# A change to a kernel

A Trainium2 kernel in raw Bass. Each change is traced through the code before it is run; then its result is given, and at the end why.

## The inputs

From the reference program:

~~~python
D_MODEL = 1024
BATCH = 1
SEQ = 256
DEPTH = 2
NSA_HEADS = 8
NSA_KV_GROUPS = 2
NSA_HPG = NSA_HEADS // NSA_KV_GROUPS
NSA_HEAD_DIM = 64
NSA_WIDTH = NSA_HEADS * NSA_HEAD_DIM
NSA_KV_WIDTH = NSA_KV_GROUPS * NSA_HEAD_DIM
NSA_N_KV = 6
CMP_BLOCK = 32
CMP_STRIDE = 16
SEL_BLOCK = 64
SEL_TOP_N = 16
WINDOW = 512
NSA_QBLOCK = 64
POOL_WINDOWS = (2, 4, 8, 16)
POOL_GROUPS = len(POOL_WINDOWS)
POOL_WIDTH = D_MODEL - NSA_WIDTH
POOL_GROUP_DIM = POOL_WIDTH // POOL_GROUPS
A_IN = NSA_WIDTH + NSA_N_KV * NSA_KV_WIDTH + 3 * NSA_HEADS + POOL_WIDTH
GLA_HEADS = 4
GLA_KEY_WIDTH = D_MODEL // 2
GLA_VAL_WIDTH = D_MODEL
GLA_DK = GLA_KEY_WIDTH // GLA_HEADS
GLA_DV = GLA_VAL_WIDTH // GLA_HEADS
GLA_GATE_RANK = 16
GLA_TAU = 16.0
GLA_CHUNK = 64
C_IN = 2 * GLA_KEY_WIDTH + 2 * GLA_VAL_WIDTH + GLA_GATE_RANK
D_FF = 4 * D_MODEL
N_EVEN = (DEPTH + 1) // 2
N_ODD = DEPTH // 2
ALPHA = (2 * DEPTH) ** 0.25
BETA = (8 * DEPTH) ** -0.25
LN_EPS = 1e-5
MASK_VALUE = -1e30
DEPTH_2 = 1
def setup_inputs(seed=0):
    out = dict(first_inputs(seed))
    for name, value in second_inputs(seed + 1).items():
        if name != "x":
            out[name + "_2"] = value
    return out
def setup_inputs(seed=0):
    import zlib
    import numpy as np
    out = dict(_drawn_inputs(seed))
    spreads = {}
    factors = {'a_cmp_pos': 8.0,
     'a_cmp_b1': 21.903,
     'c_gate_b': 5.487,
     'dn_norm_g_2': 2.846,
     'sgu_ln_g_2': 6.026,
     'sgu_ln_b_2': 37.303,
     'spatial_b_2': 2.9,
     'router_group_b_2': 6.204,
     'router_expert_b_2': 32.968,
     'ln2_b_2': 2.858}
    for name, (base, spread) in spreads.items():
        noise = np.random.default_rng([zlib.crc32(name.encode()), seed]).standard_normal(out[name].shape)
        drawn = base * np.exp(spread * noise) if base else spread * noise
        out[name] = __import__('jax').numpy.asarray(drawn.astype(out[name].dtype))
    for name, factor in factors.items():
        out[name] = (out[name] * factor).astype(out[name].dtype)
    return out
~~~

## The kernel

This version passes the check below. Parts that the changes do not touch are left out, as marked.

~~~python
from contextlib import ExitStack
import concourse.bass as bass
from concourse import mybir
ALU = mybir.AluOpType
ACT = mybir.ActivationFunctionType
AX = mybir.AxisListType
F32 = mybir.dt.float32
BF16 = mybir.dt.bfloat16
F32R = mybir.dt.float32r
P = 128
T = 256
TT = T // P
D = 1024
KT = D // P
# ... lines 15 to 17 left out
RING = 3
# ... lines 19 to 35 left out
def build(nc, A, out):
    def bc(ap, shape):
        return ap.broadcast_to(shape)
    with ExitStack() as ctx:
# ... lines 40 to 42 left out
        def S(name):
            if name not in sems:
                sems[name] = ctx.enter_context(nc.semaphore(name))
            return sems[name]
# ... lines 47 to 180 left out
        s_y = carve(0, 8, T)
        u_u, u_v = carve(DB, TT, D), carve(13324, TT, D)
        u_w, u_wT = carve(DB + 2048, 8, P), carve(DB + 3072, 8, P)
        s_abT = carve(11276, T)
        xs_hi, xs_lo = (expert[:, o:o + KT * 3 * P].rearrange("p (k n) -> p k n", k=KT) for o in (0, 3072))
        e_y = [(x_hi[:].rearrange("p (t h) n -> p t h n", t=TT)[:, i].rearrange("p h n -> p (h n)"),
                x_lo[:].rearrange("p (t h) n -> p t h n", t=TT)[:, i].rearrange("p h n -> p (h n)")) for i in range(TT)]
        e_y += [(expert[:, o:o + D], expert[:, o + D:o + 2 * D]) for o in (6144, 8192, 10240)]
        e_P = expert[:, 8192:9472].rearrange("p (t n) -> p t n", t=TT)
        e_xT = carve(10240, KT, T)
        e_lT = carve(14864, P, p=20)
        e_PT = expert[:, 12288:13568].rearrange("p (s n) -> p s n", s=SLOT_TILES)
        e_cl = expert[:, 13568:13584].rearrange("p (t a e) -> p t a e", t=TT, a=2)
        e_sg, e_h = carve(13584, 2, T), carve(14096, 2, T)
        e_lg = carve(14608, TT, 20)
        e_sm = carve(14656, 16, TT, 4)
        e_el = carve(14784, TT, 16)
        e_c = carve(14816, SLOT_TILES, PER_GROUP)
        e_of = carve(14836, 4, GROUPS)
        r_hi, r_lo = ((expert[:, 6144 + i * D:6144 + (i + 1) * D], o[:, KT // 2:].rearrange("p k n -> p (k n)")) for i, o in enumerate((o_hi, o_lo)))
        e_hi, e_lo = (t[:, 0:TT] for t in (o_hi, o_lo))
        def by_k(ap):
            return ap.rearrange("p (k q) -> p k q", k=KT)
        chunks = []
        def cols(pre, src, c0, n, first=0):
            for i in range(n):
                c = c0 + W * i
                chunks.append(((pre, first + i), [((0, P), src[:, c:c + W].rearrange("(k p) n -> p k n", p=P), (KT, W))]))
        def paired(pre, src, c0, n, first=0):
            for i in range(n):
                c, r = c0 + 2 * W * (i // 2), D // 2 * (i % 2)
                chunks.append(((pre, first + i), [((0, P), src[r:r + D // 2, c:c + 2 * W].rearrange("(k p) n -> p k n", p=P), (KT // 2, 2 * W))]))
        def rowsof(pre, src, r0, n, first=0):
            for i in range(n):
                r = r0 + W * i
                chunks.append(((pre, first + i), [((0, P), src[r:r + W, :].rearrange("(k p) n -> p k n", p=P), (2, D))]))
        aw = A["a_w_in"][0]
        cols("aq", aw, 0, 1)
        cols("acmp", aw, 512, 1)
        cols("aq", aw, 256, 1, 1)
        cols("au", aw, 1304, 2)
        chunks.append(("cmp_w1", [(v, A["a_cmp_w1"][0, v].rearrange("(k p) n -> p k n", p=P), (16, 64)) for v in range(2)]))
        for name, c in (("ak", 768), ("av", 768 + P)):
            chunks.append((name, [(a, aw[:, c + W * a:c + W * a + P].rearrange("(k p) n -> p k n", p=P), (KT, P)) for a in range(2)]))
        wo = A["a_w_out"][0]
        for i in range(2):
            chunks.append((("aout", i), [((64 * g, 64), wo[256 * g + 128 * i:256 * g + 128 * i + 128, :].rearrange("(k p) n -> p k n", p=64), (2, D))
                                         for g in range(2)]))
        rowsof("aout", wo, 512, 2, 2)
        def mlp_stream(l):
            w1, w2 = A["mlp_w1"][l], A["mlp_w2"][l]
            for c in range(NFF):
                cols(f"f{l}w1", w1, W * c, 1, c)
                if 0 < c < NFF - 1:
                    rowsof(f"f{l}w2", w2, W * (c - 1), 1, c - 1)
            rowsof(f"f{l}w2", w2, W * (NFF - 2), 2, NFF - 2)
        mlp_stream(0)
        cwi = A["c_w_in"][0]
        paired("gv", cwi, 1024, 2)
        cols("gq", cwi, 0, 2)
        cols("gk", cwi, 512, 2)
        paired("gv", cwi, 1024 + 2 * W, 2, 2)
        cols("gr", cwi, 2048, 4)
        rowsof("gout", A["c_w_out"][0], 0, 4)
        mlp_stream(1)
        wi = A["w_in_2"][0]
        UV = 3072 + 1024 + 16
        paired("uv", wi, UV + 1024, 2, 4)
        for hb in range(2):
            for i in range(3):
                paired(("q", "k", "v")[i], wi, D * i + 512 * hb, 2, 2 * hb)
            if hb == 0:
                paired("z", wi, 3072, 4)
                paired("gd", wi, UV + 2048, 4)
            else:
                paired("gs", wi, UV + 3072, 4)
                paired("uv", wi, UV + 1024 + 2 * W, 2, 6)
        paired("uv", wi, UV, 4)
        paired("yd", A["w_dn_out_2"][0], 0, 4)
        paired("yg", A["w_sgu_out_2"][0], 0, 4)
# ... lines 261 to 267 stand in the diff
        chunks.append((("ed", NEXP - 1), [("down", (NEXP - 1, 0), (2, D))]))
        def place(largest, g):
            i = (g - largest) % GROUPS
            return i + 1 if i else 0
        def tiles_of(e):
            return (0, 1) if e < PER_GROUP else (e // PER_GROUP + 1,)
        def slot_x(x_, xs, s):
            return x_[:, :, s * P:(s + 1) * P] if s < TT else xs[:, :, (s - TT) * P:(s - TT + 1) * P]
        last_of = [PER_GROUP * (i + 1) - 1 for i in range(GROUPS - 1)] + [NEXP - 2]
        def parity(e, s):
            return s if s < TT else e % 2
        def h_count(e, s):
            return sum(len(tiles_of(i)) for i in range(e)) + (s == 1) + 1
        def y_bank(s, half):
            return 4 + 2 * (s if s < TT else s % 2) + half
        def out_bank(t, half):
            return ((6, 7), (0, 2))[t][half]
        index = {name: n for n, (name, _) in enumerate(chunks)}
        split = [name for name, _ in chunks if name != "cmp_w1"]
        part = {name: m for m, name in enumerate(split)}
        first_expert = [name[0] for name, _ in chunks].index("gu")
        slots = [n % RING for n in range(first_expert)]
        order = [(first_expert + i) % RING for i in range(RING)] + [RING]
        slots += [order[i % (RING + 1)] for i in range(len(chunks) - first_expert)]
        held = {}
        before = []
        for n, slot in enumerate(slots):
            before.append(held.get(slot))
            held[slot] = n
        def ring_at(n):
# ... lines 298 to 304 stand in the diff
            return t[:, n, :].rearrange("p (k n) -> p k n", k=KT)
        def rowview(t, n):
            return t[:, n, :].rearrange("p (k n) -> p k n", k=2)
        def arrived(eng, name):
            s, v = landed[name]
            eng.wait_ge(S(f"weights{s}"), v)
        use, used = {}, [0] * 8
        cmp_used = []
        reached = [0]
        pieces_for = {}
        filled, filled_by = [], {}
        def claim(pe, name, bank):
            n = used[bank]
            used[bank] += 1
            use[name] = bank, n
            if n:
                pe.wait_ge(S(f"evac{bank}"), n)
            return PS[:, bank, :]
        def close(ins, name, chunk=None):
            bank, n = use[name]
            ins.then_inc(S(f"full{bank}"), 1)
            pieces_for[name] = reached[0]
            filled_by[name] = len(filled)
            if chunk is not None:
                release[chunk] = f"full{bank}", n + 1
        def full(eng, name):
            bank, n = use[name]
            eng.wait_ge(S(f"full{bank}"), n + 1)
            return PS[:, bank, :]
        def evacuated(ins, name):
            ins.then_inc(S(f"evac{use[name][0]}"), 1)
        def read_out(eng, name):
            bank, n = use[name]
            eng.wait_ge(S(f"evac{bank}"), n + 1)
        turn = [0]
        def nxt(lo=0, hi=8):
            turn[0] += 1
            return lo + turn[0] % (hi - lo)
        block = ctx.enter_context(nc.Block())
        @block.tensor
        def _(pe):
            passed = [0]
            mm = nc.tensor.matmul
            def flat(ap):
                return ap.rearrange("p a b -> p (a b)")
            def spent(ins, chunk):
                passed[0] += 1
                ins.then_inc(S("w_spent"), 1)
                release[chunk] = "w_spent", passed[0]
            def take(chunk):
                m = part[chunk]
                reached[0] = m + 1
                pe.wait_ge(S("pieces_split"), m + 1)
                return m % PARTS
            def take_high(chunk):
                m = part[chunk]
                reached[0] = m + 1
                pe.wait_ge(S("hi_split"), m + 1)
                return m % PARTS
            def take_low(chunk):
                pe.wait_ge(S("pieces_split"), part[chunk] + 1)
            def high_products(out, w, x, token, first):
                for i in range(2):
                    a, b = (x[i], w) if token else (w, x[i])
                    mm(out, a, b, start=first and i == 0, stop=False, skip_group_check=True)
            def low_product(out, w, x, token, last):
                a, b = (x[0], w) if token else (w, x[0])
                return mm(out, a, b, start=False, stop=last, skip_group_check=True)
            def products(out, a_hi, a_lo, b_hi, b_lo, first, last):
                mm(out, a_hi, b_hi, start=first, stop=False, skip_group_check=True)
                mm(out, a_hi, b_lo, start=False, stop=False, skip_group_check=True)
                return mm(out, a_lo, b_hi, start=False, stop=last, skip_group_check=True)
            def by_feature(chunk, a_hi=x_hi, a_lo=x_lo, lo=0, hi=8, ready=None):
                n = take_high(chunk)
                wh, wl = colview(w_hi, n), colview(w_lo, n)
                ps = claim(pe, chunk, nxt(lo, hi))
                for m in range(2):
                    for k in range(KT):
                        if m == 0 and k % 2 == 0 and ready is not None:
                            read_out(pe, ready[k // 2])
# ... lines 385 to 406 left out
            def very_first(chunk, lo, ready):
# ... lines 408 to 410 left out
                for half in range(2):
                    ks = range(KT // 2 * half, KT // 2 * (half + 1))
                    pe.wait_ge(S("hi_split" if half else "first_hi"), 1)
                    for x_ in (x_hi, x_lo):
                        for m in range(2):
                            for k in ks:
# ... lines 417 to 424 left out
                    for m in range(2):
                        for k in ks:
# ... lines 427 to 599 left out
            def row_products(n, k0, t, half, first, last):
                wh, wl = rowview(w_hi, n), rowview(w_lo, n)
                for k in range(2):
                    c, b = slice(t * P, (t + 1) * P), slice(half * BANK, (half + 1) * BANK)
                    ins = products(PS[:, 2 * t + half, :], o_hi[:, k0 + k, c], o_lo[:, k0 + k, c], wh[:, k, b], wl[:, k, b],
                                   first and k == 0, last and k == 1)
                return ins
            def by_rows(chunk, k0, pre, first):
                n = take_high(chunk)
                wh, wl = rowview(w_hi, n), rowview(w_lo, n)
                for low in range(2):
                    if low:
                        take_low(chunk)
                    for t in range(TT):
                        for half in range(2):
                            if first and not low:
                                claim(pe, (pre, t, half), 2 * t + half)
                            for k in range(2):
                                c, b, out = slice(t * P, (t + 1) * P), slice(half * BANK, (half + 1) * BANK), PS[:, 2 * t + half, :]
                                if low:
                                    ins = low_product(out, wl[:, k, b], (o_hi[:, k0 + k, c],), True, False)
                                else:
                                    high_products(out, wh[:, k, b], (o_hi[:, k0 + k, c], o_lo[:, k0 + k, c]), True, first and k == 0)
                spent(ins, chunk)
            def last_rows(chunks, k0, pre, ready, ln=None, then=None):
                n = [0, 0]
                for i in range(2):
                    pe.wait_ge(S(ready[i][0]), ready[i][1])
                    n[i] = take(chunks[i])
                    for half in range(2):
                        ins = row_products(n[i], k0 + 2 * i, 0, half, False, i == 1)
                        if i == 1:
                            close(ins, (pre, 0, half))
                for half in range(2):
                    for i in range(2):
# ... lines 635 to 638 left out
                        ins = row_products(n[i], k0 + 2 * i, 1, half, False, i == 1)
# ... lines 640 to 724 left out
            def gathered(out, r, k, slots, first):
                for t in range(TT):
                    ins = mm(out, r[t][:, k * P:(k + 1) * P], e_P[:, t, slots], start=first and t == 0, stop=t == TT - 1, skip_group_check=True)
                return ins
            def gate_up(e, half):
                if e == 0:
                    n = part[("gu", half)] % PARTS
                    pe.wait_ge(S("first_high"), half + 1)
                else:
                    n = take_high(("gu", 2 * e + half))
# ... lines 735 to 738 left out
                elif half == 0:
                    todo = [(low, s, ks) for ks in ((0, 1), (2, 3)) for low in range(2) for s in tiles]
                else:
                    todo = [(0, s, ks) for ks in ((0, 1), (2, 3)) for s in tiles] + [(1, s, range(4)) for s in tiles]
                for low, s, ks in todo:
                    if low:
                        ps = PS[:, use[("gu", e, s)][0], :]
                        if s == tiles[0]:
                            if 3 in ks:
                                take_low(("gu", 2 * e + half))
                            else:
                                pe.wait_ge(S("first_low"), 1)
                    else:
                        ps = PS[:, use[("gu", e, s)][0], :] if half or 0 not in ks else claim(pe, ("gu", e, s), parity(e, s) + 2 * (e == 1))
                        if e == 0 and s == tiles[0] and 2 in ks:
                            take_high(("gu", half))
                    ps = ps.rearrange("p (u n) -> p u n", u=2)
                    xh, xl = slot_x(x_hi, xs_hi, s), slot_x(x_lo, xs_lo, s)
                    for k in ks:
# ... lines 758 to 765 left out
                    if low and half:
                        close(ins, ("gu", e, s), ("gu", 2 * e + 1) if s == tiles[-1] else None)
                    elif low and s == tiles[-1] and 3 in ks:
                        spent(ins, ("gu", 2 * e))
# ... lines 770 to 781 left out
            def hidden_spread(e, s):
                read_out(pe, ("gu", e, s))
# ... lines 784 to 794 left out
            def hidden_turned(e):
                for s in tiles_of(e):
                    read_out(pe, ("gu", e, s))
# ... lines 798 to 1030 left out
            for j in range(2):
                ps = claim(pe, ("gu", j), nxt())
                for h in (2 * j, 2 * j + 1):
                    ins = mm(ps[:, (h - 2 * j) * T:(h - 2 * j + 1) * T], c_k2[:, h, :], c_v[:, 0, h * T:(h + 1) * T], start=True, stop=True)
                close(ins, ("gu", j))
# ... lines 1036 to 1038 left out
            for j in range(2):
                read_out(pe, ("gu", j))
# ... lines 1041 to 1069 left out
            def norm_sums(what, hb, j, count, squares, bank=None):
                pe.wait_ge(S(squares), count * hb + j + 1)
# ... lines 1072 to 1347 left out
        def _(ve):
# ... lines 1349 to 1393 left out
            def low_half(l, t, b):
# ... lines 1395 to 1399 left out
                ks, ts = slice(4 * b, 4 * b + 4), slice(t * P, (t + 1) * P)
                v.tensor_tensor(x_lo[:, ks, ts], n_v[:, ks, ts], x_hi[:, ks, ts].bitcast(F32), ALU.subtract).then_inc(S("x_split"), 1)
            def affine_half(l, t, b):
                ps = bank((f"nT{l}", t, b, 1), 0 if t else 1)
                ks, ts = slice(4 * b + 2, 4 * b + 4), slice(t * P, (t + 1) * P)
# ... lines 1405 to 1408 left out
                if (t, b) != (0, 1):
                    read_out(ve, (f"nT{l}", t, b, 1))
                    v.tensor_copy(x_hi[:, ks, ts], n_v[:, ks, ts]).then_inc(S("x_hi_vector"), 1)
# ... lines 1412 to 1642 left out
            for j in range(2):
                ps = bank(("gu", j))
                evacuated(v.tensor_copy(flat(c_S[:, 2 * j:2 * j + 2]), ps), ("gu", j))
# ... lines 1646 to 1831 left out
            for i in range(4):
# ... lines 1833 to 1838 left out
                if i % 2:
                    for j in (i - 1, i):
                        ps = bank(("yT", j)).rearrange("p (k t) -> p k t", k=4)
                        ve.wait_ge(S("y_hi"), j + 1)
                        ks, ts = slice(4 * (j // 2), 4 * (j // 2) + 4), slice(j % 2 * P, (j % 2 + 1) * P)
                        evacuated(v.tensor_tensor(o_lo[:, ks, ts], ps, o_hi[:, ks, ts].bitcast(F32), ALU.subtract), ("yT", j))
# ... lines 1845 to 1915 left out
            def placed(slots):
                for t in range(TT):
                    ins = v.tensor_scalar(e_P[:, t, slots], slot_no[:, slots], sm(4)[:, t, 0:1], None, ALU.is_equal)
# ... lines 1919 to 1924 left out
            def low_half(h):
                m = part[("gu", 0)]
                lo, w, r = (x.rearrange("p (u k n) -> p u k n", u=2, n=W)[:, :, 2 * h:2 * h + 2]
                            for x in (w_lo[:, m % PARTS], w_hi[:, m % PARTS], ring_at(index[("gu", 0)])))
# ... lines 1929 to 1943 left out
            split_ahead(part[("gu", 1)] + 1, 0)
# ... lines 1945 to 1953 left out
            split_ahead(part[("gu", 2)] + 1, 0)
# ... lines 1955 to 1958 left out
            def hidden(e):
                for s in tiles_of(e):
                    ps = bank(("gu", e, s), PARTS - 1 if e else 1)
                    ve.wait_ge(S("expert_silu"), h_count(e, s))
                    evacuated(v.scalar_tensor_tensor(e_h[:, parity(e, s)], ps[:, W:], e_c[:, s, e % PER_GROUP:e % PER_GROUP + 1],
                                                     e_sg[:, parity(e, s)], ALU.mult, ALU.mult), ("gu", e, s))
# ... lines 1965 to 1977 left out
            def rest_low(ks):
                for k in ks:
# ... lines 1980 to 1998 left out
        def _(act):
# ... lines 2000 to 2309 left out
                if hb == 0:
                    for i in range(4):
                        read(("z", i))
                        z = flat(s_z[:, 2 * i:2 * i + 2])
                        a(z, z, ACT.Silu).then_inc(S("z_gate"), 1)
                for t in range(TT):
                    copy(("ot", hb, t), s_o[:, :, t * P:(t + 1) * P], lambda ps: ps.rearrange("p (h t) -> p h t", h=4))
                    keep_filled(("ot", hb, t))
                if hb == 0:
                    keep_filled(("q", 2))
                else:
                    keep_filled(("uv", 0))
            delta_norm(1)
            split_ahead(pieces_for[("uv", 0)], PARTS)
            for i in range(4):
                read(("uv", 4 + i))
                g = u_v[:, i % 2, i // 2 * BANK:(i // 2 + 1) * BANK]
                a(g, g, ACT.Gelu).then_inc(S("v_gelu"), 1)
            def u_half(i):
                copy(("uv", i), u_u[:, i % 2, i // 2 * BANK:(i // 2 + 1) * BANK], func=ACT.Gelu)
            u_half(0)
            split_ahead(pieces_for[("uv", 1)], PARTS)
            a(cst[:, 3:4], cst[:, 0:1], ACT.Sqrt)
            for t in range(TT):
                deviation(t)
            n_norm[0] += 1
            for i in range(4):
                read(("gd", i))
                g = flat(s_gd[:, 2 * i:2 * i + 2])
                a(g, g, ACT.Sigmoid).then_inc(S("gd_gate"), 1)
            split_ahead(pieces_for[("uv", 2)], PARTS)
            for i in range(4):
                read(("gs", i))
                g = flat(s_gs[:, 2 * i:2 * i + 2])
                a(g, g, ACT.Sigmoid).then_inc(S("gs_gate"), 1)
            for i in (1, 2, 3):
                u_half(i)
            for j in range(2):
                copy(("uw", j), flat(u_wT[:, 4 * j:4 * j + 4]))
            for j in range(4):
                ps = bank(("gT", j))
                a(flat(x_hi[:, 2 * j:2 * j + 2]), ps, ACT.Copy).then_inc(S("gated_hi"), 1)
            for j in range(4):
                ps = bank(("yT", j)).rearrange("p (k t) -> p k t", k=4)
                a(o_hi[:, 4 * (j // 2):4 * (j // 2) + 4, j % 2 * P:(j % 2 + 1) * P], ps, ACT.Copy).then_inc(S("y_hi"), 1)
            def turned_half(t, b):
                ps = full(act, ("rT", t, b)).rearrange("p (k n) -> p k n", k=KT // 2)
                evacuated(a(e_xT[:, KT // 2 * b:KT // 2 * (b + 1), t * P:(t + 1) * P], ps, ACT.Copy), ("rT", t, b))
            def rounded_r(t):
                act.wait_ge(S("xt_ready"), 4 * TT + t + 1)
                a(r_hi[t], xt[:, t], ACT.Copy).then_inc(S("r_hi"), 1)
            def logits_out(t):
                evacuated(a(e_lT, full(act, ("lT", t))[0:20, 0:P], ACT.Copy), ("lT", t))
            split_ahead(pieces_for[("m4", 0, 0)], 0)
            a(cst[:, 3:4], cst[:, 0:1], ACT.Sqrt)
            deviation(0)
            turned_half(0, 0)
            turned_half(0, 1)
            rounded_r(0)
            logits_out(0)
            full(act, ("m4", 1, 1))
            turned_half(1, 0)
            deviation(1)
            n_norm[0] += 1
            turned_half(1, 1)
            logits_out(1)
            rounded_r(1)
            def rounded_half(chunk, h):
                w, r = (x.rearrange("p (u k n) -> p u k n", u=2, n=W)[:, :, 2 * h:2 * h + 2]
                        for x in (w_hi[:, part[chunk] % PARTS], ring_at(index[chunk])))
                a(w, r, ACT.Copy).then_inc(S("hi_split" if h else "first_high"), 1)
            for j in range(3):
                evacuated(a(flat(x_hi[:, 2 * j:2 * j + 2]), full(act, ("x0h", j)), ACT.Copy), ("x0h", j))
            act.wait_ge(S("first_quarters"), 32)
            rounded_half(("gu", 0), 0)
            evacuated(a(flat(x_hi[:, 6:8]), full(act, ("x0h", 3)), ACT.Copy), ("x0h", 3))
            arrived(act, ("gu", 0))
            rounded_half(("gu", 0), 1)
            pieces[0] += 2
            act.wait_ge(S("router_arg"), 1)
# ... lines 2390 to 2398 stand in the diff
            split_ahead(part[("gu", 2)] + 1, 0)
            def gate(e):
                for s in tiles_of(e):
                    ps = bank(("gu", e, s))
                    a(e_sg[:, parity(e, s)], ps[:, 0:W], ACT.Silu).then_inc(S("expert_silu"), 1)
            def hidden_high(e):
                for s in tiles_of(e):
                    ps = bank(("hT", e, s))[:, 0:T].rearrange("p (k n) -> p k n", k=2)
                    c = slice(parity(e, s) * P, parity(e, s) * P + P)
                    a(e_hi[:, :, c], ps, ACT.Copy).then_inc(S("expert_hi"), 1)
            def rows_high(e):
                for s in tiles_of(e):
                    for half in range(2):
                        ps = bank(("y", s, half))
                        a(e_y[s][0][:, half * BANK:(half + 1) * BANK], ps, ACT.Copy).then_inc(S("expert_rows"), 1)
            def rest_high(ks):
                for k in ks:
                    evacuated(a(xs_hi[:, k], bank(("xsh", k), 1)[:, 0:3 * P], ACT.Copy), ("xsh", k))
            def placement_out(j):
                ps = bank(("PT", j))
                n = min(2, SLOT_TILES - 2 * j)
                evacuated(a(flat(e_PT[:, 2 * j:2 * j + n]), ps[:, 0:n * T], ACT.Copy), ("PT", j))
            gate(0)
            rest_high(range(KT // 2))
            hidden_high(0)
            rest_high(range(KT // 2, KT))
            gate(1)
            for j in range(3):
                placement_out(j)
            for e in range(2, NEXP):
                hidden_high(e - 1)
                gate(e)
                if e % PER_GROUP == 0:
                    rows_high(e - 1)
            ps = bank(("hT", NEXP - 1, SLOT_TILES - 1)).rearrange("p (k n) -> p k n", k=2)
            a(e_hi, ps, ACT.Copy).then_inc(S("expert_hi"), 1)
            rows_high(NEXP - 2)
            layer_norm(5, last=True)
        @block.gpsimd
        def _(pool):
            gp = nc.gpsimd
            steps = [0]
            def after(ins):
                steps[0] += 1
                ins.then_inc(S("pool_step"), 1)
                pool.wait_ge(S("pool_step"), steps[0])
            AFF = [(A["ln1_g"][0], A["ln1_b"][0]), (A["ln2_g"][0], A["ln2_b"][0]), (A["ln1_g"][1], A["ln1_b"][1]),
                   (A["ln2_g"][1], A["ln2_b"][1]), (A["sgu_ln_g_2"][0], A["sgu_ln_b_2"][0]),
                   (A["ln1_g_2"][0], A["ln1_b_2"][0]), (A["ln2_g_2"][0], A["ln2_b_2"][0])]
            def load_affine(n, rows=gb):
                for i in range(2):
                    gp.dma_start(rows[:, i, :], AFF[n][i].unsqueeze(0).broadcast_to([P, D])).then_inc(S("affine"), 16)
            def keep(ap, pattern, base, mult, fill=0.0):
                after(gp.affine_select(out=ap, in_=ap, compare_op=ALU.is_ge, fill=fill, base=base, pattern=pattern, channel_multiplier=mult))
            def grid(ap, b):
                return ap.rearrange("p (k b) -> p k b", b=b)
            after(gp.memset(ident[:], 1.0))
            keep(ident[:], [[-1, P]], 0, 1)
            keep(ident[:], [[1, P]], 0, -1)
            gp.tensor_copy(identb[:], ident[:]).then_inc(S("identity"), 1)
            for ap in (tri[:], tril[:], blk[:], lvl0[:], cmk[:], hmask[:], lvl[:], trif[:]):
                ins = gp.memset(ap, 1.0)
            gp.memset(caus, 0.0)
            after(gp.iota(a_ci.bitcast(mybir.dt.int32), pattern=[[1, 16]], base=1, channel_multiplier=0))
            keep(caus, [[-1, P]], 0, 1, NEG)
            gp.tensor_copy(maskb[:], caus)
            for ap in (tri[:], tril[:], blk[:]):
                keep(grid(ap, CH), [[-CH, P // CH], [0, CH]], 0, 1)
                keep(grid(ap, CH), [[CH, P // CH], [0, CH]], CH - 1, -1)
            keep(tri[:], [[1, P]], 0, -1)
            keep(tril[:], [[-1, P]], -1, 1)
            keep(cmk[:], [[P, TT], [-16, 16]], -31, 1)
            keep(hmask[:], [[-32, 4]], 0, 1)
            keep(hmask[:], [[32, 4]], 31, -1)
            gp.iota(slot_no[:].bitcast(mybir.dt.int32), pattern=[[1, SLOT_TILES * P]], base=1, channel_multiplier=0)
            after(gp.memset(onesb[:], 1.0))
            gp.tensor_copy(slot_no[:], slot_no[:].bitcast(mybir.dt.int32))
            gp.tensor_scalar(cma[:], cmk[:], -1.0, -NEG, ALU.add, ALU.mult).then_inc(S("consts"), 1)
            for g in range(4):
                gp.memset(a_rc[:, g, 16:T], 1.0 / (2 << g))
# ... lines 2479 to 2515 left out
                    gp.tensor_tensor(xt[:, t, :], xt[:, t, :], gb[:, 1, :], ALU.add).then_inc(S("xt_ready"), 1)
                if n + 1 < len(AFF) and l != 3:
                    pool.wait_ge(S("xt_ready"), (l + 1) * TT)
                    load_affine(n + 1)
            pool.wait_ge(S("hidden"), 2)
            affine(0, 0)
            pool.wait_ge(S("x_split"), 12)
            gp.dma_start(gw2[0:16, :], A["c_gate_w2"][0]).then_inc(S("gate_w"), 16)
            gp.dma_start(gw2[16:17, :], A["c_gate_b"]).then_inc(S("gate_w"), 16)
            affine(1, 1)
            pool.wait_ge(S("hidden"), NFF + 2)
            affine(2, 2)
            affine(3, 3)
            def bmask(ap):
                return ap.unsqueeze(1).broadcast_to([P, 4, P])
            for hb in range(2):
                for t in range(TT):
                    pool.wait_ge(S("decay_exp"), hb * TT + t + 1)
                    gp.tensor_tensor(s_DT[:, t], s_D[:, t], bmask(trif[:]), ALU.mult).then_inc(S("decay_masked"), 1)
                for l in range(2, LEVELS):
                    for t in range(TT):
                        read_out(pool, ("at", hb, t))
                        full(pool, ("Yl", hb, l - 1, t))
                        gp.tensor_tensor(s_Bl[:, t], s_B[:, t], bmask(lvl[:, l]), ALU.mult).then_inc(S("level_mask"), 1)
            pool.wait_ge(S("o_split"), TT + 2 + 4 + 4)
            load_affine(4, res)
            gp.dma_start(u_w, A["spatial_w_2"][0].rearrange("g t s -> t g s")).then_inc(S("sp_w"), 16)
            pool.wait_ge(S("sp_w"), 16)
            gp.affine_select(out=u_w, in_=u_w, compare_op=ALU.is_ge, fill=0.0, base=0, pattern=[[0, 8], [-1, P]],
                             channel_multiplier=1).then_inc(S("sp_w_masked"), 1)
            read_out(pool, ("yd", 3))
            load_affine(5)
            pool.wait_ge(S("xt_ready"), 5 * TT)
            read_out(pool, ("gu", 1, 1))
            load_affine(6)
        @block.sync
        def _(sp):
            for t in range(TT):
                sp.dma_start(xt[:, t], A["x"][0, t * P:(t + 1) * P, :]).then_inc(S(f"x_in{t}"), 16)
            def load_vectors():
                sp.wait_ge(S("rows_zero"), 1)
                loads = []
                def load(dst, src):
                    loads.append(sp.dma_start(dst, src).then_inc(S("vectors"), 16))
                for name, layers in (("ln1_g", 2), ("ln1_b", 2), ("ln2_g", 2), ("ln2_b", 2)):
                    r0 = VEC[name[4] + str(int(name[2]) - 1)][0]
                    load(rows[r0:r0 + 8 * layers, :], A[name].rearrange("l (a p) -> (l a) p", p=P))
                for name, src in (("pool_scale", A["a_pool_scale"][0]), ("norm_g", A["c_norm_g"][0]), ("dn_g", A["dn_norm_g_2"][0]),
                                  ("router_g", A["ln1_g_2"][0]), ("router_b", A["ln1_b_2"][0])):
                    r0, n = VEC[name]
                    load(rows[r0:r0 + n, :], src.rearrange("(a p) -> a p", p=P))
                load(rows[VEC["sp_b"][0]:VEC["sp_b"][0] + 8, :], A["spatial_b_2"][0])
                for i in range(2):
                    load(rows[VEC["cmp_b1"][0] + i:VEC["cmp_b1"][0] + i + 1, 64 * i:64 * i + 64], A["a_cmp_b1"][0, i:i + 1])
                load(rowc[0:96, :], A["conv_w_2"][0].rearrange("j (m p) -> (j m) p", p=P))
                load(rowc[96:P, :], A["a_cmp_pos"][0].rearrange("v (k e) d -> (v k) (e d)", e=2))
                assert 16 * len(loads) == VECTORS
            def load_small():
                def load(dst, src, done="small"):
                    sp.dma_start(dst, src).then_inc(S(done), 16)
                load(wga, A["a_w_in"][0][:, 1280:1304].rearrange("(k p) n -> p k n", p=P), "first_small")
                load(w2c[:], A["a_cmp_w2"][0].rearrange("v j d -> j v d"), "first_small")
                load(wsm, A["c_w_in"][0][:, 3072:3088].rearrange("(k p) n -> p k n", p=P), "first_small")
                yield
                load(poolw, A["a_pool_w"][0].rearrange("g c d -> c g d"))
                load(wsm2, A["w_in_2"][0][:, 4096:4112].rearrange("(k p) n -> p k n", p=P))
                load(w_rt[:, :, 0:4], A["router_group_w_2"][0].rearrange("(k p) n -> p k n", p=P))
                yield
                load(w_rt[:, :, 4:20], A["router_expert_w_2"][0].rearrange("(k p) n -> p k n", p=P))
                load(brt[:, 0:4], A["router_group_b_2"].broadcast_to([P, 4]))
                load(brt[:, 4:20], A["router_expert_b_2"].broadcast_to([P, 16]))
                load(adt[:, 0], A["a_log_2"].broadcast_to([P, 8]))
                load(adt[:, 1], A["dt_bias_2"].broadcast_to([P, 8]))
            def load_expert(what, e, k0, kn, ring_part, first_group):
                group = (first_group + e // PER_GROUP) % GROUPS
                src = A[f"expert_w_{what}_2"][0][bass.ds(group * PER_GROUP + e % PER_GROUP, 1)]
                if what == "down":
                    sp.dma_start(ring_part.rearrange("p (k n) -> p k n", k=2), src.rearrange("e (k p) n -> p (e k) n", p=P))\
                        .then_inc(S(f"weights{slots[n]}"), 16)
                else:
# ... lines 2596 to 2602 stand in the diff
                if n == RING:
                    load_vectors()
                if n >= RING:
                    name_before = chunks[n - RING if before[n] is None else before[n]][0]
                    if name_before in part:
                        sp.wait_ge(S("pieces_split"), part[name_before] + 1)
                    else:
                        sp.wait_ge(S(f"full{cmp_used[0]}"), cmp_used[1] + 1)
                if n == 0:
                    (_, src, _), = parts
                    for h, name in enumerate(("first_weights", "weights0")):
                        dst = ring[:, 0, h * PIECE // 2:(h + 1) * PIECE // 2].rearrange("p (k n) -> p k n", n=W)
                        sp.dma_start(dst, src[:, h * KT // 2:(h + 1) * KT // 2, :]).then_inc(S(name), 16)
                    continue
                if name[0] in ("gu", "ed"):
                    if first_group is None:
                        sp.wait_ge(S("first_known"), 1)
                        first_group = sp.value_load(first[0:1, 0:1], min_val=0, max_val=GROUPS - 1)
                    for what, (e, k0), (kn, _) in parts:
                        load_expert(what, e, k0, kn, ring_at(n), first_group)
                    continue
                for where, src, (k, c) in parts:
                    if name in ("cmp_w1", "ak", "av"):
                        dst = ring_at(n).rearrange("p (k v n) -> p k v n", v=2, n=c)[:, :, where, :]
                    else:
                        p0, pn = where
                        dst = ring_at(n)[p0:p0 + pn].rearrange("p (k n) -> p k n", n=c)
                    sp.dma_start(dst, src).then_inc(S(f"weights{slots[n]}"), 16)
                if n == RING or 5 < n:
                    next(small, None)
            for i in range(2 * TT):
                t, c = i // 2, slice(i % 2 * BANK, (i % 2 + 1) * BANK)
                sp.wait_ge(S("xt_ready"), 5 * TT + i + 1)
                sp.dma_start(out[0, t * P:(t + 1) * P, c], xt[:, t, c]).then_inc(S("stored"), 16)
            sp.wait_ge(S("stored"), 32 * TT)
NAMES = ["x", "a_w_in", "a_cmp_pos", "a_cmp_w1", "a_cmp_b1", "a_cmp_w2", "a_pool_w", "a_pool_scale", "a_w_out", "c_w_in",
         "c_gate_w2", "c_gate_b", "c_norm_g", "c_w_out", "ln1_g", "ln1_b", "ln2_g", "ln2_b", "mlp_w1", "mlp_w2", "w_in_2",
         "conv_w_2", "a_log_2", "dt_bias_2", "dn_norm_g_2", "w_dn_out_2", "sgu_ln_g_2", "sgu_ln_b_2", "spatial_w_2",
         "spatial_b_2", "w_sgu_out_2", "w_out_2", "ln1_g_2", "ln1_b_2", "router_group_w_2", "router_group_b_2",
         "router_expert_w_2", "router_expert_b_2", "expert_w_gate_2", "expert_w_up_2", "expert_w_down_2", "ln2_g_2", "ln2_b_2"]
def kernel(**inputs):
    import numpy as np
    import concourse.bacc as bacc
    from concourse.bass_utils import run_bass_kernel_spmd
    nc = bacc.Bacc("TRN2", target_bir_lowering=False, num_devices=1)
    arrays, aps = {}, {}
    for name in NAMES:
        a = np.ascontiguousarray(inputs[name])
        arrays[f"in_{name}"] = a
        aps[name] = nc.dram_tensor(f"in_{name}", a.shape, mybir.dt.from_np(a.dtype), kind="ExternalInput").ap()
    out = nc.dram_tensor("out_x", (1, T, D), F32, kind="ExternalOutput").ap()
    build(nc, aps, out)
    r = run_bass_kernel_spmd(nc, [arrays], core_ids=[0])
    return r.results[0]["out_x"]
~~~

## The check

Each version is built for the chip and then run in the instruction-level simulator with its race detector on. The run must end, and the outputs must be finite and agree with the reference within bounds. A version can fail by a data race, a semaphore race, a deadlock, NaN or inf, wrong values, a read of memory that it has not written, or a refusal by the build. The simulator fills memory that was never written with NaN and refuses most reads of bytes that still belong to an earlier tile.

## Change 1, to the kernel above

~~~diff
--- before.py
+++ after.py
@@ -261,7 +261,7 @@
         rowsof("sout", A["w_out_2"][0], 0, 4)
         for e in range(NEXP):
             for h in range(2):
-                ks = [(KT // 2 * h, KT // 2)] if (e, h) != (0, 0) else [(0, 2), (2, 2)]
+                ks = [(KT // 2 * h, 2), (KT // 2 * h + 2, 2)] if e == 0 else [(KT // 2 * h, KT // 2)]
                 chunks.append((("gu", 2 * e + h), [(what, (e, k0), (kn, W)) for k0, kn in ks for what in ("gate", "up")]))
             if e:
                 chunks.append((("ed", e - 1), [("down", (e - 1, 0), (2, D))]))
@@ -298,7 +298,7 @@
             return ring[:, slots[n], :] if slots[n] < RING else ring_e[:, 0:PIECE]
         landed, count = {}, [0] * (RING + 1)
         for n, (name, parts) in enumerate(chunks):
-            count[slots[n]] += 32 if name == ("gu", 0) else 16 * len(parts)
+            count[slots[n]] += 32 if name in (("gu", 0), ("gu", 1)) else 16 * len(parts)
             landed[name] = slots[n], count[slots[n]]
         release = {}
         def colview(t, n):
@@ -2390,9 +2390,10 @@
             a(e_sm[:, 3], e_sm[:, 3], ACT.Exp).then_inc(S("router_exp"), 1)
             sem, value = release[split[part[("gu", 1)] - PARTS]]
             act.wait_ge(S(sem), value)
+            act.wait_ge(S("first_quarters"), 64)
+            rounded_half(("gu", 1), 0)
             arrived(act, ("gu", 1))
-            for h in range(2):
-                rounded_half(("gu", 1), h)
+            rounded_half(("gu", 1), 1)
             act.wait_ge(S("router_arg"), 2)
             a(e_sm[:, 12, :, 0:1], e_sm[:, 12, :, 0:1], ACT.Exp).then_inc(S("router_exp"), 1)
             a(cst[:, 3:4], cst[:, 0:1], ACT.Silu)
@@ -2596,7 +2597,7 @@
                     o = PIECE // 2 * (what == "up")
                     sp.dma_start(ring_part[:, o:o + PIECE // 2].rearrange("p (k n) -> p k n", n=W)[:, k0 % (KT // 2):k0 % (KT // 2) + kn, :],
                                  src.rearrange("e (k p) n -> p (e k) n", p=P)[:, k0:k0 + kn, :])\
-                        .then_inc(S("first_quarters" if (e, k0, kn) == (0, 0, 2) else f"weights{slots[n]}"), 16)
+                        .then_inc(S("first_quarters" if (e, k0 % (KT // 2), kn) == (0, 0, 2) else f"weights{slots[n]}"), 16)
             first_group = None
             small = load_small()
             for n, (name, parts) in enumerate(chunks):
~~~

### Trace

1. The diff, hunk by hunk.
 - Hunk 1: chunk ("gu", 1) now has four parts, k0 = 4 and 6 with kn = 2, each for gate and up, where it had two with kn = 4.
 - Hunk 2: the `count` entry for ("gu", 1) is fixed at 32.
 - Hunk 3: ACT waits `first_quarters` at 64, rounds half 0 of ("gu", 1), then calls `arrived`, then rounds half 1.
 - Hunk 4: the test in `load_expert` becomes `(e, k0 % (KT // 2), kn) == (0, 0, 2)`, so `first_quarters` gains increments from ("gu", 1).

2. Parts and addresses. With KT = 8, h = 0 gives (0, 2), (2, 2), as before. With h = 1 it gives (4, 2), (6, 2). In `load_expert`, `k0 % (KT // 2)` is 0 and 2, so the destination rows are 0:2 and 2:4 within each half of the piece (gate at 0, up at PIECE // 2). The source rows are 4:6 and 6:8. The four DMAs cover the same bytes as the earlier two, with no overlap. For e > 0, kn is 4 and the new test is false. The addressing closes.

3. Counts. ("gu", 0): k0 = 0 gate and up go to `first_quarters`, 16 + 16 = 32; k0 = 2 gate and up go to `weights{slot}`, 32. ("gu", 1): k0 = 4 gives another 32 on `first_quarters`, total 64; k0 = 6 gives 32 on `weights{slot}`. That agrees with `count[slots[n]] += 32 if name in (("gu", 0), ("gu", 1))`. Every later `landed` value on that slot starts from the right base. The final 64 is reachable, so no wait is starved of increments.

4. Does `rounded_half(("gu", 1), 0)` read only landed bytes? It reads ring rows 0:2 of both u, exactly the k0 = 4 DMAs. The wait at 64 needs all four quarter DMAs complete, and four is the full set. Half 1 reads rows 2:4 after `arrived`, the k0 = 6 pair. The writes to `w_hi` still follow `act.wait_ge(S(sem), value)`. Its increments are unchanged: `first_high` for h = 0 and `hi_split` for h = 1, with PE waiting `first_high` at half + 1. This part holds. Vector's wait before reading ring bytes of ("gu", 1) lies in lines left out.

5. The older wait on the shared semaphore: `act.wait_ge(S("first_quarters"), 32)` then `rounded_half(("gu", 0), 0)`. Before the change only two DMAs ever incremented it, so 32 meant both had landed. Now four do. Can ("gu", 1) increments arrive before that wait is met?

6. SP's order. The chunks before the experts end with `rowsof("sout", ..., 0, 4)`, so the sequence is sout 0, 1, 2, 3, gu 0, gu 1. Call first_expert F. Slots: gu 0 at F % 3, whose holder was F - 3, sout 1; gu 1 at (F + 1) % 3, whose holder was F - 2, sout 2. The waits before issue are `pieces_split` at part[sout 1] + 1 for gu 0 and part[sout 2] + 1 for gu 1, plus `first_known` once. SP issues gu 0's four DMAs, waits only for the split of sout 2, and issues gu 1's four. That split concerns an earlier chunk, and neither it nor `first_known` says that gu 0's quarters have landed or that ACT has passed its wait at 32. `next(small, None)` adds no wait.

7. Might queue order save it? The Trainium skill's DMA page states that completion is not FIFO per issuing engine: each of up to 16 SDMA engines posts its own +1, and two in-flight DMAs sharing a semaphore can fill each other's count. Concretely, gate k0 = 0 may have given 16, up k0 = 0 only 12, and gate k0 = 4 four: the sum is 32 while four engines' share of up is still in flight. ACT would then read ring rows 0:2 of the up half too early. The wait at 32 can therefore be met by different increments, and no line orders the latter two DMAs behind it.

8. Is the same pattern present on `weights{slot}`? gu 0 and gu 1 use different slots there, and a refill of a slot waits for the previous holder's `pieces_split` (after `cmp_w1`, for the `full` count of the matmuls that read it), so its increments are ordered behind the reader. The first chunk likewise uses `first_weights` and `weights0` separately for its two halves. Only `first_quarters` now mixes two in-flight chunks.

9. Weighing. Counts, addresses and the new wait at 64 hold, and nothing printed deadlocks. The fault is the wait at 32, with four unordered DMAs on one semaphore. It needs no particular schedule to be detected as a semaphore race; the too-early ring read is its possible consequence, ranked after it. The forecast is a semaphore race on `first_quarters`.

Verdict before the run: it fails with a semaphore race (chance of passing: 9 in 100).

### Result

The version failed with a semaphore race.

~~~text
SemaphoreRace: Activation (I-10969) waits for semaphore $214 first_quarters >= 32, which can be met by SP (I-11847) (incremented it to 16), SP (I-11848) (incremented it to 32) and also by SP (I-11860) (incremented it to 48), SP (I-11861) (incremented it to 64): on hardware the wait may pass after either.
~~~

## Trying a fix

Steps 5 to 7 found this fault. ACT's wait I-10969 counts `first_quarters` to 32, meant for I-11847 and I-11848 of ("gu", 0); I-11860 and I-11861, which bring 48 and 64, are the k0 = 4 pair of ("gu", 1) and need a semaphore of their own.

~~~diff
--- before.py
+++ after.py
@@ -2391,5 +2391,5 @@
             sem, value = release[split[part[("gu", 1)] - PARTS]]
             act.wait_ge(S(sem), value)
-            act.wait_ge(S("first_quarters"), 64)
+            act.wait_ge(S("second_quarters"), 32)
             rounded_half(("gu", 1), 0)
             arrived(act, ("gu", 1))
@@ -2598,5 +2598,5 @@
                     sp.dma_start(ring_part[:, o:o + PIECE // 2].rearrange("p (k n) -> p k n", n=W)[:, k0 % (KT // 2):k0 % (KT // 2) + kn, :],
                                  src.rearrange("e (k p) n -> p (e k) n", p=P)[:, k0:k0 + kn, :])\
-                        .then_inc(S("first_quarters" if (e, k0 % (KT // 2), kn) == (0, 0, 2) else f"weights{slots[n]}"), 16)
+                        .then_inc(S(("second_quarters" if k0 else "first_quarters") if (e, k0 % (KT // 2), kn) == (0, 0, 2) else f"weights{slots[n]}"), 16)
             first_group = None
             small = load_small()
~~~

Each of the two semaphores now has exactly two DMAs, which sum to the 32 its wait asks for, so no other increment can stand in. The `weights` counts stay as they were. The patch takes one more semaphore, likely available. The remaining risk is Vector's left-out read of ("gu", 1); likely it follows ACT's `hi_split`. Chance of passing: 84 in 100.

The patched version passed the check.

The run confirms that a semaphore for each pair closes the race in the simulator; the patched version was not run on a chip. This is a cure: each wait now asks for the full sum of its own two DMAs. The quarter split stays, with no wait added and no overlap given up. The forecast's remark on Vector's read guessed at left-out lines; the pass covers it only for the simulator. No printed line shows another place to mend.

## Why change 1 failed

An increment that a wait does not count, and that could fill its count in place of one that it counts, is safe only if ordered after the wait or after the increments it counts; the Trainium skill's DMA page gives the basis. Before the change the test required k0 to be 0, so no later DMA could fill the count. A chip would be exposed too: that page reports stale reads on trn2 from two in-flight DMAs sharing a semaphore, so ACT could round unlanded bytes.

The trace in hindsight. The forecast was right. Steps 5 to 7 decided it: the older wait, SP's missing order between the two chunks, and the shared count, with 16 + 12 + 4 = 32 as a correct example of an early pass. Step 3's totals agree with the message. Step 4 left Vector's wait on the bytes of ("gu", 1) open because those lines are left out; the patched version, which keeps the split into quarters, closes that only for the simulator. The trace named no separate second fault; the early ring read follows from the same wait, and the repair removes it.

To carry over. When a change sends further DMAs to an existing semaphore, recheck the older, lower waits as well as the new one: if the added DMAs can be issued before such a wait has passed, and nothing orders them behind the DMAs it counted, its count no longer shows which data landed.
